# A change to a kernel

A Trainium2 kernel in Tile. Each change is traced through the code before it is run; then its result is given, and at the end why.

## The inputs

From the reference program:

~~~python
D_MODEL = 1024
BATCH = 1
SEQ = 1024
DEPTH = 1
HEAD_DIM = 64
BRANCH_WIDTH = D_MODEL // 2
A_GROUPS = ((128, 1), (512, 4), (2048, 16))
A_HEADS = BRANCH_WIDTH // HEAD_DIM
B_HEADS = BRANCH_WIDTH // HEAD_DIM
B_KV_HEADS = B_HEADS // 4
M_HEADS = 4
M_HEAD_DIM = BRANCH_WIDTH // M_HEADS
N_MEM = 256
GRID_W = 64
ROPE_THETA = 10000.0
Q_BLOCK = 128
NORM_EPS = 1e-6
NEG_INF = -1e30
N_BRANCHES = 3
A_QKV = 3 * len(A_GROUPS) * A_HEADS * HEAD_DIM
B_Q = B_HEADS * HEAD_DIM
B_KV = B_KV_HEADS * HEAD_DIM
M_Q = M_HEADS * M_HEAD_DIM
SPLIT_SIZES = (A_QKV, B_Q, B_KV, B_KV, M_Q, BRANCH_WIDTH, BRANCH_WIDTH, BRANCH_WIDTH, N_BRANCHES * D_MODEL)
IN_WIDTH = A_QKV + B_Q + 2 * B_KV + M_Q + 3 * BRANCH_WIDTH + N_BRANCHES * D_MODEL
kernel_name = 'hybrid_dilated_axial_memory_block'
_drawn_inputs = setup_inputs
def setup_inputs(seed: int = 0) -> dict:
    key = jax.random.key(seed)
    ks = jax.random.split(key, 16)
    nrm = jax.random.normal
    f32 = jnp.float32
    return {
        'x': nrm(ks[0], (BATCH, SEQ, D_MODEL), f32),
        'mem': nrm(ks[1], (BATCH, N_MEM, D_MODEL), f32),
        'g_pre': 1.0 + 0.05 * nrm(ks[2], (DEPTH, D_MODEL), f32),
        'w_in': nrm(ks[3], (DEPTH, D_MODEL, IN_WIDTH), f32) * D_MODEL ** -0.5,
        'b_merge': 0.1 * nrm(ks[4], (DEPTH, N_BRANCHES * D_MODEL), f32),
        'q_norm': 1.0 + 0.05 * nrm(ks[5], (DEPTH, HEAD_DIM), f32),
        'k_norm': 1.0 + 0.05 * nrm(ks[6], (DEPTH, HEAD_DIM), f32),
        'g_mem': 1.0 + 0.05 * nrm(ks[7], (DEPTH, D_MODEL), f32),
        'w_mem_kv': nrm(ks[8], (DEPTH, D_MODEL, 2 * M_Q), f32) * D_MODEL ** -0.5,
        'w_br_a': nrm(ks[9], (DEPTH, BRANCH_WIDTH, D_MODEL), f32) * BRANCH_WIDTH ** -0.5,
        'w_br_b': nrm(ks[10], (DEPTH, BRANCH_WIDTH, D_MODEL), f32) * BRANCH_WIDTH ** -0.5,
        'w_br_m': nrm(ks[11], (DEPTH, BRANCH_WIDTH, D_MODEL), f32) * BRANCH_WIDTH ** -0.5,
        'w_out': nrm(ks[12], (DEPTH, D_MODEL, D_MODEL), f32) * D_MODEL ** -0.5,
        'g_post': 1.0 + 0.05 * nrm(ks[13], (DEPTH, D_MODEL), f32),
    }
def setup_inputs(seed=0):
    import zlib
    import numpy as np
    out = dict(_drawn_inputs(seed))
    spreads = {}
    factors = {'q_norm': 10.486, 'k_norm': 3.782, 'g_mem': 8.0, 'w_br_a': 5.11}
    for name, (base, spread) in spreads.items():
        noise = np.random.default_rng([zlib.crc32(name.encode()), seed]).standard_normal(out[name].shape)
        drawn = base * np.exp(spread * noise) if base else spread * noise
        out[name] = __import__('jax').numpy.asarray(drawn.astype(out[name].dtype))
    for name, factor in factors.items():
        out[name] = (out[name] * factor).astype(out[name].dtype)
    return out
~~~

## The kernel

This version passes the check below. Parts that the changes do not touch are left out, as marked.

~~~python
from contextlib import ExitStack
import numpy as np
import concourse.bass as bass
import concourse.tile as tile
from concourse import mybir
from concourse._compat import with_exitstack
F32 = mybir.dt.float32
R = mybir.dt.float32r
AF = mybir.ActivationFunctionType
OP = mybir.AluOpType
AX = mybir.AxisListType
D = 1024
S = 1024
NT = 8
P = 128
EPS = 1e-6
HD = 64
DIL = (1, 4, 16)
C_ID, C_GP, C_GM, C_BM, C_END = 0, 130, 138, 146, 426
B_COS, B_SIN, B_QN, B_QS, B_KN, B_KS = 0, 512, 170, 234, 298, 362
M_SCALE = 128 ** -0.5
def key_blocks(g):
    if g == 2:
        return [(c, 128) for c in range(0, S, 128)]
    L = S // DIL[g]
    out = []
    for c0 in range(0, S, L):
        out.append((c0, 64))
        out += [(c0 + o, 128) for o in range(64, L - 64, 128)]
        out.append((c0 + L - 64, 64))
    return out
def window(g, T):
    if g == 2:
        return T * 128, T * 128 + 128, 256
    L = S // DIL[g]
    c0 = (T * 128) // L * L
    lo = max(T * 128 - 64, c0)
    hi = min(T * 128 + 192, c0 + L)
    return lo, hi, lo - (T * 128 - 64)
@with_exitstack
def block(ctx: ExitStack, tc: tile.TileContext, x, xT, memT, cst, msk, bcst, tabA, gpost,
          wu, wb, wmem, wbr, wout, out):
    nc = tc.nc
    V, A, G, PE = nc.vector, nc.scalar, nc.gpsimd, nc.tensor
    const = ctx.enter_context(tc.tile_pool(name="const", bufs=1))
    hp = ctx.enter_context(tc.tile_pool(name="hp", bufs=16))
    wp = ctx.enter_context(tc.tile_pool(name="wp", bufs=2))
    ps = ctx.enter_context(tc.tile_pool(name="ps", bufs=1, space=bass.MemoryType.PSUM))
    dram = ctx.enter_context(tc.tile_pool(name="dram", bufs=1, space=bass.MemoryType.DRAM))
    def psd():
        return ps.tile([P, 512], F32, name="d", tag="d", bufs=2)
    bank = {}
    def phase_psum(name, s2=0, s1=0, t=0, o=0):
        assert 2 * s2 + s1 + t + o <= 6
        bank["n"] = (s2, s1, t, o)
        bank["pool"] = tc.tile_pool(name=name, bufs=1, space=bass.MemoryType.PSUM, reuse_waits="tile")
        bank["p"] = bank["pool"].__enter__()
    def end_psum():
        bank["pool"].__exit__(None, None, None)
    def pss():
        return bank["p"].tile([P, 2, 512], F32, name="sc", tag="s2", bufs=bank["n"][0])
    def pss1():
        return bank["p"].tile([P, 512], F32, name="s1", tag="s1", bufs=bank["n"][1])
    def pst():
        return bank["p"].tile([P, 4, 128], F32, name="tr", tag="t", bufs=bank["n"][2])
    def pso():
        return bank["p"].tile([P, 512], F32, name="ov", tag="o", bufs=bank["n"][3])
    phase_psum("ps_m", s1=3, t=2, o=1)
    cs = const.tile([P, C_END], F32, name="cs")
    nc.sync.dma_start(cs, cst)
    ident = cs[:, C_ID:C_ID + 128]
    ones = const.tile([P, 1], F32, name="ones")
    V.memset(ones, 1.0)
    mhalf = const.tile([P, 16], F32, name="mhalf")
    V.memset(mhalf, -0.5)
    rb = const.tile([P, S], F32, name="rb")
    rcol = const.tile([P, NT], F32, name="rcol")
    nrcol = const.tile([P, NT], F32, name="nrcol")
    rsq = const.tile([P, NT], F32, name="rsq")
    hbm = const.tile([P, 24], F32, name="hbm")
    V.tensor_scalar(hbm, cs[:, C_BM:C_BM + 24], 0.5, None, op0=OP.mult)
    def split(dst_h, dst_l, src):
        A.activation(dst_h, src, AF.Copy)
        V.tensor_tensor(dst_l, src, dst_h.bitcast(F32), op=OP.subtract)
    extra = []
    def load_w(src, n=1024):
        if extra:
            extra.append(extra.pop(0))
        raw = (extra[0] if extra else wp).tile([P, 1024], F32, name="wr", bufs=WR)
        nc.sync.dma_start(raw[:, :n], src)
        wh = wp.tile([P, 1024], R, name="wh")
        wl = wp.tile([P, 1024], R, name="wl")
        split(wh[:, :n], wl[:, :n], raw[:, :n])
        k = n // 128
        return (wh[:, :n].rearrange("p (k f) -> p k f", k=k),
                wl[:, :n].rearrange("p (k f) -> p k f", k=k))
    def passes(out_ps, terms):
        n = len(terms)
        for i, (a, b) in enumerate(terms):
            PE.matmul(out_ps, a, b, start=i == 0, stop=i == n - 1)
    def rstd_of(dst, ssq, n, post=None):
        G.tensor_scalar(dst, ssq, 1.0 / n, EPS, op0=OP.mult, op1=OP.add)
        w = dst.shape[-1]
        G.tensor_tensor(dst, dst, mhalf[:, :w], op=OP.pow)
        if post is not None:
            G.tensor_scalar(dst, dst, post, None, op0=OP.mult)
    ctx.enter_context(tc.manual_schedule(engines={mybir.EngineType.PE}))
    hh = [hp.tile([P, S], R, name=f"hh{k}", tag="big") for k in range(8)]
    hl = [hp.tile([P, S], R, name=f"hl{k}", tag="big") for k in range(8)]
    def dense(w, half, dst):
        wh, wl = w
        t = slice(half * 512, half * 512 + 512)
        for k in range(8):
            PE.matmul(dst, wh[:, k, :], hh[k][:, t], start=k == 0, stop=False)
            yield 216
            PE.matmul(dst, wh[:, k, :], hl[k][:, t], start=False, stop=False)
            yield 216
            PE.matmul(dst, wl[:, k, :], hh[k][:, t], start=False, stop=k == 7)
            yield 216
# ... lines 120 to 122 left out
    def prepare(n):
        if n == len(queue) and n in early and n not in ready:
            ready[n] = early[n]()
        if n < len(queue) and n not in ready:
            ready[n] = queue[n][0]()
    done = [0]
    def run_items(count):
        for _ in range(count):
            n = done[0]
            prepare(n)
            prepare(n + 1)
            yield from queue[n][1](ready.pop(n))
            done[0] += 1
    def cost_items(count):
        return sum(q[2] for q in queue[done[0]:done[0] + count])
    def weave(count, att=None, att_cost=0.0, lead=1.0, prio=ATT_PRIO):
# ... lines 139 to 142 left out
        while live_d or live_a:
            if live_d and (not live_a or a / att_cost >= min(1.0, d / dc * lead)):
                try:
                    d += next(dg)
# ... lines 147 to 155 left out
    UNIT = 48 * 216.0
    def add_unit(src, evac):
        def gen(w):
            for half in range(2):
                p = psd()
                yield from dense(w, half, p)
                evac(half, p)
        queue.append((lambda: load_w(src), gen, UNIT))
    fp = {}
    thd = dram.tile([24, P, S], F32, name="thd")
    spilled = set()
    def add_filler(j):
        spilled.add(j)
        def evac(half, p):
            th = fp["p"].tile([P, 512], F32, name="fth", bufs=2)
            V.tensor_tensor(th, p, rb[:, half * 512:half * 512 + 512], op=OP.mult)
            A.activation(th, th, AF.Tanh, scale=0.5, bias=hbm[:, j:j + 1])
            nc.sync.dma_start(thd[j, :, half * 512:half * 512 + 512], th)
        add_unit(wu[U_M + j], evac)
    def add_gate(i, p_):
        def evac(half, p):
            th = fp["p"].tile([P, 512], F32, name="fth", bufs=2)
            V.tensor_tensor(th, p, rb[:, half * 512:half * 512 + 512], op=OP.mult)
            A.activation(p, th, AF.Tanh, scale=0.5)
            V.scalar_tensor_tensor(th, p, 1.0, th, op0=OP.add, op1=OP.mult)
            nc.sync.dma_start(g2d[i, p_, :, half * 512:half * 512 + 512], th)
        add_unit(wu[U_G + 4 * i + p_], evac)
    g2d = dram.tile([3, 4, P, S], F32, name="g2d")
    od = dram.tile([3, 4, P, S], F32, name="od")
    lbd = dram.tile([8, S], F32, name="lbd")
    rld = dram.tile([8, S], F32, name="rld")
    std = dram.tile([4, 2, 3, 2, S], F32, name="std")
    wgd = dram.tile([4, 2, 3, S], F32, name="wgd")
    tsd = dram.tile([4, 4, P, 2, 512], F32, name="tsd")
    def pool(name, side="left"):
        p = tc.tile_pool(name=name, bufs=1, side=side, reuse_waits="tile")
        return p, p.__enter__()
    def close(p):
        p.__exit__(None, None, None)
# ... lines 195 to 198 left out
    KS = kvl.tile([P, 2, S], R, name="KS")
    VS = kvl.tile([P, NT, 2, 64], F32, name="VS")
    kmh = ml.tile([P, 4, 256], R, name="kmh")
    kml = ml.tile([P, 4, 256], R, name="kml")
    vmh = ml.tile([P, 2, 4, 128], R, name="vmh")
    vml = ml.tile([P, 2, 4, 128], R, name="vml")
    xk = [st.tile([P, S], F32, name=f"xk{k}") for k in range(8)]
    acc = st.tile([P, S], F32, name="acc")
    def cols_of(col, acc, n):
        p = pst()
        for T in range(n):
            PE.transpose(p[:, T, :], acc[:, T * 128:T * 128 + 128], ident)
        V.tensor_reduce(col, p[:, :n], axis=AX.X, op=OP.add)
    def rows_of(col, n):
        p = pst()
        for T in range(n):
            PE.transpose(p[:, T, :], col[:, T:T + 1].to_broadcast([P, 128]), ident)
        return p[:, :n].rearrange("p a b -> p (a b)")
    def x_tile(k):
        g = cs[:, C_GP + k:C_GP + k + 1]
        for e in range(2):
            t = slice(e * 512, e * 512 + 512)
            A.activation(hh[k][:, t], xk[k][:, t], AF.Copy, scale=g)
            V.scalar_tensor_tensor(hl[k][:, t], xk[k][:, t], g, hh[k][:, t].bitcast(F32), op0=OP.mult, op1=OP.subtract)
    def x_sq(k):
        if k == 0:
            A.activation(acc, xk[k], AF.Square)
        else:
            A.activation(xk[k], xk[k], AF.Square)
            V.tensor_tensor(acc, acc, xk[k], op=OP.add)
    def fetch_wb(c0):
        raws = []
        for i in range(2):
            raw = wp.tile([P, 1024], F32, name="wr", bufs=WR)
            raws.append(raw.rearrange("p (k f) -> p k f", k=4))
        return raws, mb.tile([P, 8, 256], R, name="wbh"), mb.tile([P, 8, 256], R, name="wbl")
    def load_wb(c0):
        raws, th, tl = fetch_wb(c0)
        for i in range(2):
            nc.sync.dma_start(raws[i], wb[:, 4 * i:4 * i + 4, c0:c0 + 256])
            split(th[:, 4 * i:4 * i + 4], tl[:, 4 * i:4 * i + 4], raws[i])
        return th, tl
    def proj_tok(w, T, dst):
        th, tl = w
        t = slice(T * 128, T * 128 + 128)
        for k in range(8):
            PE.matmul(dst, hh[k][:, t], th[:, k], start=k == 0, stop=False)
            yield 109
            PE.matmul(dst, hl[k][:, t], th[:, k], start=False, stop=False)
            yield 109
            PE.matmul(dst, hh[k][:, t], tl[:, k], start=False, stop=k == 7)
            yield 109
    def qk_norm_rope(p, nh, T, Ct, St, post, dst):
        w = nh * 64
        t1 = mb.tile([P, 256], F32, name="t1b", bufs=2)
        t2 = mb.tile([P, 256], F32, name="t2b", bufs=2)
        A.activation(t2[:, :w], p[:, :w], AF.Square)
        ss = mb.tile([P, 4], F32, name="ssb", bufs=2)
# ... lines 257 to 270 left out
    def k_norm(p, T):
# ... lines 272 to 274 left out
        ss = st.tile([P, 2, 2], F32, name="kss", bufs=4)
# ... lines 276 to 287 left out
    def kv_out(n, kn):
        tp = pst()
        for t in range(2):
            PE.transpose(tp[:, t, :], kn[:, t].rearrange("p a b -> p (a b)"), ident)
        kd = KS[:, :, n * 256:n * 256 + 256]
        for kv in range(2):
            src = tp[kv * 64:kv * 64 + 64, 0:2, :].rearrange("p t q -> p (t q)")
            A.activation(kd[0:64, kv], src, AF.Copy)
            if kv:
                A.activation(kd[64:128, kv], src, AF.Copy)
            V.tensor_tensor(kd[64:128, kv], src, kd[kv * 64:kv * 64 + 64, kv].bitcast(F32), op=OP.subtract)
    def kv_proj():
        banks = [pss1(), pss1(), pss1(), pso()]
        th, tl = wkv
        for k in range(8):
            if k == 7:
                rstd_cols()
            for T in range(NT):
                dst = banks[T // 2][:, T % 2 * 256:T % 2 * 256 + 256]
                t = slice(T * 128, T * 128 + 128)
                for i, (a, b) in enumerate([(hh[k][:, t], th[:, k]), (hl[k][:, t], th[:, k]), (hh[k][:, t], tl[:, k])]):
                    PE.matmul(dst, a, b, start=k == 0 and T % 2 == 0 and i == 0, stop=k == 7 and T % 2 == 1 and i == 2)
        return banks
    def rstd_cols():
        for i in range(2):
            cols_of(rcol[:, 4 * i:4 * i + 4], acc[:, i * 512:i * 512 + 512], 4)
        rstd_of(rcol, rcol, D)
        G.tensor_tensor(rsq, rcol, rcol, op=OP.mult)
        G.tensor_scalar(rsq, rsq, 1.0 / HD, None, op0=OP.mult)
        fp["rstd"] = G.tensor_scalar(nrcol, rcol, -1.0, None, op0=OP.mult)
    mh, mlo, mm, part, kns = [], [], [], [], []
    def mem_prep(c):
        if c == 0:
            mm.extend(st.tile([P, 256], F32, name=f"macc{i}") for i in range(2))
        mh.append(st.tile([P, 4, 256], R, name=f"mh{c}", tag=f"xk{2 + c}"))
        mlo.append(st.tile([P, 4, 256], R, name=f"ml{c}", tag=f"xk{4 + c}"))
# ... lines 324 to 332 left out
    def kn_mult(n):
        t1, ss = part[n]
        kn = st.tile([P, 2, 2, 64], F32, name="kn", bufs=4)
        kns.append(kn)
        V.tensor_tensor(kn, t1, ss[:, :, :, None].to_broadcast([P, 2, 2, 64]), op=OP.mult)
        for t in range(2):
            T = 2 * n + t
            vv = banks[n].rearrange("q (t h d) -> q t h d", t=2, h=4)[:, t, 2:4]
            r = rcol[:, T:T + 1]
            A.activation(VS[:, T], vv, AF.Copy, scale=r)
    def kv_gen(banks):
        def src(n):
            return banks[n].rearrange("q (t h d) -> q t h d", t=2, h=4)[:, :, 0:2], 2 * n
        for i in range(2):
            kt.append(st.tile([P, 4, 2, 2, 64], F32, name=f"kt{i}", tag=f"xk{6 + i}"))
# ... lines 348 to 358 left out
    def b_q(c, w):
        for T in range(NT):
            p = psd() if T % 2 else pss1()
            yield from proj_tok(w, T, p[:, 0:256])
            qk_norm_rope(p, 4, T, tabs["Cq"], tabs["Sq"], -0.125, QN[T][:, 4 * c:4 * c + 4])
    PROJ = 8 * 24 * 109.0
    raws, *wkv = fetch_wb(512)
    def load_wkv(i):
        nc.sync.dma_start(raws[i // 2][:, i % 2 * 2:i % 2 * 2 + 2], wb[:, 2 * i:2 * i + 2, 512:768])
    def split_wkv(i):
        split(wkv[0][:, 2 * i:2 * i + 2], wkv[1][:, 2 * i:2 * i + 2], raws[i // 2][:, i % 2 * 2:i % 2 * 2 + 2])
# ... lines 370 to 375 left out
    bt = st.tile([P, 1024], F32, name="bt")
    nc.sync.dma_start(bt, bcst)
    ET = mybir.EngineType
# ... lines 379 to 381 left out
    for nm in ("Ck", "Sk", "Cq", "Sq"):
        tabs[nm] = (st if nm[1] == "k" else mb).tile([P, NT, 64], F32, name=nm)
    def table(nm, src, gv, E):
        E.tensor_tensor(tabs[nm], bt[:, src:src + 512].rearrange("p (t d) -> p t d", t=NT),
                        cs[:, gv:gv + 64][:, None, :].to_broadcast([P, NT, 64]), op=OP.mult)
# ... lines 387 to 401 left out
    for c in range(2):
        t = st.tile([P, 4, 256], F32, name=f"mt{c}", tag=f"xk{c}")
# ... lines 404 to 414 left out
    def mem_norm_a():
        mm.append(st.tile([P, 2], F32, name="col"))
        cols_of(mm[2], mm[0], 2)
        with tc.high_priority(offset=200):
            rstd_of(mm[2], mm[2], D)
    def mem_norm_b():
        mm.append(st.tile([P, 256], F32, name="mbc"))
        V.tensor_copy(mm[3], rows_of(mm[2], 2))
    def kv_prep(u):
        raw = wp.tile([P, 1024], F32, name="wr", bufs=WR)
        nc.sync.dma_start(raw, wmem[u])
        wh = wp.tile([P, 1024], R, name="wh")
        wl = wp.tile([P, 1024], R, name="wl")
        A.activation(wh, raw, AF.Copy)
        V.tensor_tensor(wl, raw, wh.bitcast(F32), op=OP.subtract)
        return wh.rearrange("p (k f) -> p k f", k=8), wl.rearrange("p (k f) -> p k f", k=8)
    def kv_evac(u, p):
        t = st.tile([P, 256], F32, name="kvt", bufs=2)
        V.scalar_tensor_tensor(t, p[:, 0:256], -M_SCALE if u < 4 else 1.0, mm[3], op0=OP.mult, op1=OP.mult)
        if u < 4:
            split(kmh[:, u], kml[:, u], t)
        else:
            def tail():
                tp = pst()
                for j in range(2):
                    PE.transpose(tp[:, j, :], t[:, j * 128:j * 128 + 128], ident)
                split(vmh[:, :, u - 4, :], vml[:, :, u - 4, :], tp[:, 0:2, :])
            late.append(tail)
    def add_kv(u):
        def gen(w):
            wh, wl = w
            p = psd()
            for k in range(8):
                if u == 0 and k == MN_A:
                    mem_norm_a()
                if u == 0 and k == MN_B:
                    mem_norm_b()
                for i, (a, b) in enumerate([(wh[:, k, :], mh[k // 4][:, k % 4]), (wh[:, k, :], mlo[k // 4][:, k % 4]), (wl[:, k, :], mh[k // 4][:, k % 4])]):
                    PE.matmul(p[:, 0:256], a, b, start=k == 0 and i == 0, stop=k == 7 and i == 2)
                    yield 109
                if u and k == KV_K and late:
                    late.pop()()
            kv_evac(u, p)
        queue.append((lambda: kv_prep(u), gen, 24 * 109.0))
    MQ = {}
    def mq_unit(h):
        def evac(half, p):
            if half == 0:
                MQ[h] = (mt_.tile([P, S], R, name="mqh", bufs=1), mt_.tile([P, S], R, name="mql", bufs=1))
            qh, ql = MQ[h]
            t = slice(half * 512, half * 512 + 512)
            split(qh[:, t], ql[:, t], p)
            if late:
                late.pop()()
        add_unit(wu[U_MQ + h], evac)
    for u in range(8):
        add_kv(u)
    mq_unit(0)
    weave(8)
    close(startp)
    qp, ql_ = pool("qn")
    QN = [ql_.tile([P, 8, 64], F32, name=f"qn{T}") for T in range(NT)]
    mtp, mt_ = pool("mt")
    fp["p"] = mt_
    def m_att(h):
        qh, ql = MQ[h]
        for _ in range(4):
            yield 250
        st = {}
        def scores(n):
            sv = pss1().rearrange("p (t k) -> p t k", t=2)
            nm = mt_.tile([P, 2], F32, name="mnm", bufs=3)
            l = mt_.tile([P, 2], F32, name="mls", bufs=3)
            pm = mt_.tile([P, 2, 256], F32, name="pm", bufs=2)
            for j in range(2):
                t = slice((2 * n + j) * 128, (2 * n + j) * 128 + 128)
                passes(sv[:, j], [(qh[:, t], kmh[:, h]), (qh[:, t], kml[:, h]), (ql[:, t], kmh[:, h])])
            V.tensor_reduce(nm, sv, axis=AX.X, op=OP.min)
            V.tensor_tensor(nm, nm, rcol[:, 2 * n:2 * n + 2], op=OP.mult)
            for j in range(2):
                A.activation(pm[:, j], sv[:, j], AF.Exp, scale=nrcol[:, 2 * n + j:2 * n + j + 1], bias=nm[:, j:j + 1],
                             accum_out=l[:, j:j + 1])
            rl = mt_.tile([P, 2], F32, name="mrl", bufs=4)
            V.reciprocal(rl, l)
            for j in range(2):
                V.tensor_scalar(pm[:, j], pm[:, j], rl[:, j:j + 1], None, op0=OP.mult)
            st[n] = pm
        def trans(n):
            pm = st[n]
            tp = pst().rearrange("p (k t) q -> p k t q", k=2)
            for kt in range(2):
                for j in range(2):
                    PE.transpose(tp[:, kt, j, :], pm[:, j, kt * 128:kt * 128 + 128], ident)
            ph = mt_.tile([P, 2, 256], R, name="mph", bufs=2)
            pl = mt_.tile([P, 2, 256], R, name="mpl", bufs=2)
            split(ph, pl, tp.rearrange("p k t q -> p k (t q)"))
            st[n] = (ph, pl)
        def pv(n):
            ph, pl = st.pop(n)
            o = pso()
            terms = []
            for kt in range(2):
                terms += [(vmh[:, kt, h], ph[:, kt]), (vmh[:, kt, h], pl[:, kt]), (vml[:, kt, h], ph[:, kt])]
            passes(o[:, 0:256], terms)
            om = mt_.tile([P, 256], F32, name="om", bufs=2)
            A.activation(om, o[:, 0:256], AF.Copy)
            nc.sync.dma_start(od[2, h, :, n * 256:n * 256 + 256], om)
        for n in range(7):
            if n < 4:
                scores(n)
            yield 654
            if 0 <= n - 2 < 4:
                trans(n - 2)
            yield 436
            if 0 <= n - 3 < 4:
                pv(n - 3)
            yield 654
    M_COST = 1000.0 + 7 * (654 * 2 + 436.0)
    queue.append((lambda: load_wb(0), lambda w: b_q(0, w), PROJ))
    mq_unit(1)
    queue.append((lambda: load_wb(256), lambda w: b_q(1, w), PROJ))
    mq_unit(2)
    mq_unit(3)
    add_gate(2, 2)
    early[len(queue)] = lambda: load_w(wu[U_G + 11])
    weave(1)
    weave(2, m_att(0), M_COST, 1.2)
    weave(2, m_att(1), M_COST, 1.2)
    weave(1, m_att(2), M_COST, 1.0)
    weave(1, m_att(3), M_COST, 1.0)
    close(mtp)
    close(mbp)
    close(mlp)
    end_psum()
    phase_psum("ps_b", s1=2, t=3, o=1)
    with tc.tile_pool(name="ba", bufs=1, reuse_waits="tile") as ba:
        fp["p"] = ba
        QQ = {}
        def q_prep(T):
            if T:
                QQ[T] = (ba.tile([P, 8, 128], R, name="QH", bufs=2), ba.tile([P, 8, 128], R, name="QL", bufs=2))
            QH, QL = [v.rearrange("p (j e) q -> p e j q", e=2) for v in QQ[T]]
            tp = pst()
            for j in range(4):
                PE.transpose(tp[:, j, :], QN[T][:, 2 * j:2 * j + 2].rearrange("p a b -> p (a b)"), ident)
            for e in range(2):
                a, b = slice(e * 64, e * 64 + 64), slice(64 - e * 64, 128 - e * 64)
                A.activation(QH[a, e], tp[a], AF.Copy)
                A.activation(QH[b, e], tp[a], AF.Copy)
            for e in range(2):
                a = slice(e * 64, e * 64 + 64)
                V.tensor_tensor(QL[0:64, e], tp[a], QH[a, e].bitcast(F32), op=OP.subtract)
        KB = ba.tile([P, 2, S], R, name="KB")
        QQ[0] = (ba.tile([P, 8, 128], R, name="QH", bufs=2), ba.tile([P, 8, 128], R, name="QL", bufs=2))
        lh = ba.tile([P, 512], R, name="blh")
        ll = ba.tile([P, 512], R, name="bll")
        lsum = [ba.tile([P, 512], F32, name=f"bl{i}") for i in range(2)]
        one = ba.tile([P, 1], R, name="one")
        nmt = [ba.tile([P, 68], F32, name=f"bnm{i}") for i in range(2)]
        def b_const():
            G.tensor_scalar(KB[64:68], ones[64:68, :, None].to_broadcast([4, 2, S]), -1.0, None, op0=OP.mult)
            G.tensor_copy(KB[0:64], KS[0:64].bitcast(F32))
            G.tensor_copy(one, ones)
            for t in nmt:
                V.memset(t, 0.0)
        half = [slice(0, 512), slice(512, 1024)]
        def token_block(k):
            tb = [ba.tile([P, 512], F32, name=f"tb{j}", bufs=1) for j in range(4)]
            def whole(dst, i, e):
                return lambda: V.tensor_tensor(dst, hh[i][:, half[e]].bitcast(F32), hl[i][:, half[e]].bitcast(F32), op=OP.add)
            def sub(dst, x, y):
                return lambda: V.tensor_tensor(dst, x, y, op=OP.subtract)
            def store(j, src):
                def fn():
                    h = ba.tile([P, 512], R, name="tbh", bufs=2)
                    l = ba.tile([P, 512], R, name="tbl", bufs=2)
                    split(h, l, src)
                    for x, part in enumerate((h, l)):
                        nc.sync.dma_start(tsd[j, k, :, x], part.bitcast(F32))
                return fn
            b11, b12, b22, b21 = tb
            return [whole(b12, k, 1), whole(b11, k, 0), sub(b11, b12, b11), store(0, b11),
                    whole(b22, k + 4, 1), sub(b12, b22, b12), store(2, b12),
                    sub(b22, b22, b11), store(1, b22), whole(b21, k + 4, 0), sub(b21, b21, b22), store(3, b21)]
        def b_att():
            st = {}
            blocks = []
            def row_max(i, x):
                T, kv = divmod(i, 2)
                j, c = divmod(x, 2)
                if x == 0:
                    st[i] = dict(n=ba.tile([P, 4, 2], F32, name="bn2", bufs=2))
                QH, _ = QQ[T]
                s = pst().rearrange("p a b -> p (a b)")
                PE.matmul(s, QH[:, kv * 4 + j], KS[:, kv, c * 512:c * 512 + 512], start=True, stop=True)
                fp["last"] = V.tensor_reduce(st[i]["n"][:, j, c:c + 1], s, axis=AX.X, op=OP.min)
                if x == 7:
                    V.tensor_tensor(nmt[i % 2][:, 64:68], st[i]["n"][:, :, 0], st[i]["n"][:, :, 1], op=OP.min)
            def shift(i):
                T, kv = divmod(i, 2)
                tp = pst()
                PE.transpose(tp[0:68, 0, :], nmt[i % 2], ident)
                V.tensor_tensor(QQ[T][1][64:68, 4 * kv:4 * kv + 4], tp[64:68, 0:1, :].to_broadcast([4, 4, 128]),
                                ident[64:68, 64:68, None].to_broadcast([4, 4, 128]), op=OP.mult)
            def scores(i, kt):
                T, kv = divmod(i, 2)
                d = st[i]
                QH, QL = QQ[T]
                s = pss1()
                t, h = slice(kt * 128, kt * 128 + 128), slice(4 * kv, 4 * kv + 4)
                PE.matmul(s, KS[:, kv, t], QH[:, h], start=True, stop=False)
                PE.matmul(s, KB[0:68, kv, t], QL[0:68, h], start=False, stop=True)
                pp = ba.tile([P, 512], F32, name="bp", bufs=BP)
                A.activation(pp, s, AF.Exp, scale=-1.0)
                if kt == 1:
                    G.tensor_tensor(lsum[i % 2], d[0], pp, op=OP.add)
                elif kt > 1:
                    G.tensor_tensor(lsum[i % 2], lsum[i % 2], pp, op=OP.add)
                d[kt] = pp
            def pv(i):
                T, kv = divmod(i, 2)
                d = st[i]
                o = pso()
                for kt in range(NT):
                    e = kt % 2
                    PE.matmul(o[e * 64:e * 64 + 64], VS[:, kt, kv], d.pop(kt), start=kt < 2, stop=kt >= NT - 2)
                d["ob"] = ba.tile([64, 512], F32, name="obt", bufs=2)
                A.activation(d["ob"], o[64:128], AF.Copy)
                V.tensor_tensor(d["ob"], d["ob"], o[0:64], op=OP.add)
                split(lh, ll, lsum[i % 2])
            def final(i):
                T, kv = divmod(i, 2)
                d = st.pop(i)
                lt = pst().rearrange("p a b -> p (a b)")[0:1]
                passes(lt, [(one, x) for x in (lh, ll)])
                lr = ba.tile([1, 512], F32, name="blr", bufs=2)
                A.activation(lr, lt, AF.Copy)
                nc.sync.dma_start(lbd[4 * kv:4 * kv + 4, T * 128:T * 128 + 128], lr.rearrange("p (j q) -> p j q", j=4))
                ob = d["ob"]
                for j in range(4):
                    h = kv * 4 + j
                    nc.sync.dma_start(od[1, h // 2, (h % 2) * 64:(h % 2) * 64 + 64, T * 128:T * 128 + 128],
                                      ob[:, j * 128:j * 128 + 128])
            b_const()
            q_prep(0)
            yield 436
            for _ in range(6):
                yield 300
            for n in range(128 + LAG_F + 8):
                if n < 128:
                    i, x = divmod(n, 8)
                    row_max(i, x)
                    if n in (16, 40, 64, 88):
                        blocks += token_block((n - 16) // 24)
                    if blocks and 2 <= x <= 6:
                        with tc.issue_after(fp["last"].ins):
                            blocks.pop(0)()
                    yield 216
                    if i % 2 and i < 15 and x == 4:
                        q_prep((i + 1) // 2)
                        yield 436
                else:
                    yield END_PAD
                if n % 8 == LAG_S % 8 and 0 <= n - LAG_S < 128:
                    shift((n - LAG_S) // 8)
                    yield 109
                m = n - LAG_T
                if m < 0:
                    yield START_PAD
                elif m < 128:
                    scores(*divmod(m, 8))
                    yield 432
                m = n - LAG_P
                if 0 <= m < 128 and m % 8 == 7:
                    pv(m // 8)
                    yield 8 * 432
                m = n - LAG_F
                if m >= 0 and m % 8 == 7 and m < 128:
                    final(m // 8)
                    yield 432
        B_COST = 128 * 1080.0 + 16 * (218 + 432 + 109) + 1800 + LAG_T * START_PAD + (LAG_F + 8) * END_PAD
        ng = 0
        for i in (2, 1, 0):
            for p_ in range(4):
                if (i, p_) not in ((2, 0), (2, 1), (2, 2)) + GATES_A:
                    add_gate(i, p_)
                    ng += 1
        for j in FILL_B:
            add_filler(j)
            ng += 1
        early[len(queue)] = lambda: load_w(wu[2])
        weave(ng, b_att(), B_COST, B_LEAD, B_PRIO)
        rl = ba.tile([P, 64], F32, name="rl")
        nc.sync.dma_start(rl, lbd.rearrange("h (a b) -> (h a) b", b=64))
        V.reciprocal(rl, rl)
        nc.sync.dma_start(rld.rearrange("h (a b) -> (h a) b", b=64), rl)
    close(qp)
    close(kvp)
    end_psum()
    phase_psum("ps_a", s1=4, t=2)
    pss1()
    cbp, cb = pool("cb", "right")
    abp, ab = pool("ab")
    with tc.tile_pool(name="aa", bufs=1, reuse_waits="tile") as aa:
        fp["p"] = aa
        mask = aa.tile([P, 384], F32, name="mask")
        nc.sync.dma_start(mask, msk)
        tab = aa.tile([P, 2, S], F32, name="tab")
        nc.sync.dma_start(tab, tabA)
        vd = aa.tile([P, 2, 4, 2, 64], F32, name="vda")
        G.memset(vd, 0.0)
        V.tensor_tensor(tab[:, 0], tab[:, 0], rb, op=OP.mult)
        G.tensor_tensor(tab[:, 1], tab[:, 1], rb, op=OP.mult)
        def half_of(ap, half, g):
            if g == 0:
                return ap[:, half * 512:half * 512 + 512]
            n = S // DIL[g] // 2
            return ap.rearrange("p (r u) -> p r u", r=DIL[g])[:, :, half * n:half * n + n]
        def classes(ap, g):
            return ap if g == 0 else ap.rearrange("p (u r) -> p r u", r=DIL[g])
        OPS = {}
        def rope_half(o, half, p, scale, g):
            t = slice(half * 512, half * 512 + 512)
            t1 = ab.tile([P, 512], F32, name="t1a", bufs=3)
            t2 = ab.tile([P, 512], F32, name="t2a", bufs=3)
            cos, sin = tab[:, 0, t], tab[:, 1, t]
            def mult(out, x, y):
                if scale is None:
                    return V.tensor_tensor(out, x, y, op=OP.mult)
                return V.scalar_tensor_tensor(out, x, scale, y, op0=OP.mult, op1=OP.mult)
            for a in range(4):
                i, j = slice(32 * a, 32 * a + 32), slice(32 * (a ^ 1), 32 * (a ^ 1) + 32)
                mult(t2[i], p[j], sin[j])
            fp["last"] = mult(t1, p, cos)
            G.tensor_tensor(half_of(o, half, g), classes(t1, g), classes(t2, g), op=OP.add)
        def add_a(p_, g):
            base = (p_ * 3 + g) * 3
            d = OPS[p_, g] = {}
            def qk_evac(name, scale):
                def evac(half, p):
                    if half == 0:
                        d[name] = ab.tile([P, S], F32, name=f"a{name}", bufs=2)
                    rope_half(d[name], half, p, scale, g)
                return evac
            def v_evac(half, p):
                if half == 0:
                    d["vt"] = aa.tile([P, S], F32, name="vta", bufs=1)
                vt = d["vt"]
                n = S // DIL[g]
                rv = rb[:, half * 512:half * 512 + 512]
                if g == 0:
                    dst = vt[:, half * 512:half * 512 + 512]
                else:
                    r = DIL[g]
                    dst = vt.rearrange("p (r u) -> p r u", r=r)[:, :, half * (n // 2):(half + 1) * (n // 2)]
                    p, rv = [v.rearrange("p (u r) -> p r u", r=r) for v in (p, rv)]
                fp["last"] = V.tensor_tensor(dst, p, rv, op=OP.mult)
                if half == 1 and g < 2:
                    for h in range(2):
                        hs = slice(h * 64, h * 64 + 64)
                        for e in range(2):
                            src = vt[hs].rearrange("p (r u) -> p r u", r=DIL[g])[:, :, e * (n - 64):e * (n - 64) + 64]
                            G.tensor_copy(vd[hs, e, :DIL[g], h], src)
            units = [(base, qk_evac("q", -0.125)), (base + 1, qk_evac("k", None)), (base + 2, v_evac)]
            for u, evac in units if base else units[::-1]:
                add_unit(wu[u], evac)
        def item(p_, g):
            blocks = key_blocks(g)
            d, st, raws = {}, {}, {}
            full = [i for i, b in enumerate(blocks) if b[1] == 128]
            part = [i for i, b in enumerate(blocks) if b[1] == 64]
            order = full + part
            pos = {b: i for i, b in enumerate(order)}
            def values(i0):
                if i0 == 0:
                    d["vs"] = aa.tile([P, 12, 2, 64], F32, name="avs", bufs=1)
                vs, vt = d["vs"], d["ops"]["vt"]
                grp = order[i0:i0 + 4]
                tp = pst()
                for j, b in enumerate(grp):
                    c, m = blocks[b]
                    if m == 128:
                        src = vt[:, c:c + m]
                    else:
                        src = vd[:, int(c % (S // DIL[g]) > 0), c // (S // DIL[g])].rearrange("p z u -> p (z u)")
                    PE.transpose(tp[:, j, :], src, ident)
                n = len(grp)
                A.activation(vs[:, i0:i0 + n].rearrange("p b h d -> p b (h d)"), tp[:, :n], AF.Copy)
            def blocks_of(T):
                lo, hi, _ = window(g, T)
                return [(i, c - lo, m) for i, (c, m) in enumerate(blocks) if lo <= c < hi]
            def scores(b):
                if b == 0:
                    d["ops"] = OPS.pop((p_, g))
                    d["lx"] = aa.tile([P, 2, NT], F32, name="lxa", bufs=2)
                    d["sts"] = cb.tile([P, 2, 2, NT], F32, name="sts", bufs=2)
                qa, ka = d["ops"]["q"], d["ops"]["k"]
                for j in range(4):
                    T = 4 * b + j
                    lo, hi, _ = window(g, T)
                    n = hi - lo
                    if j % 2 == 0:
                        banks = [pss1(), pss1()]
                    raws[T] = [x[:, j % 2 * 256:j % 2 * 256 + n] for x in banks]
                    for h in range(2):
                        hs = slice(h * 64, h * 64 + 64)
                        PE.matmul(raws[T][h], qa[hs, T * 128:T * 128 + 128], ka[hs, lo:hi], start=True, stop=True)
            def soft(T):
                lo, hi, mo = window(g, T)
                n = hi - lo
                sts, lx, sv = d["sts"], d["lx"], raws.pop(T)
                pr = aa.tile([P, 576], F32, name="pra", bufs=5)
                for h in range(2):
                    src = pr[:, h * n:h * n + n]
                    bias = sts[:, h, 0, T:T + 1]
                    moved = n == 192 and (h == 0) == (blocks_of(T)[0][2] == 64)
                    raw = pr[:, 384:576] if moved else src
                    fp["last"] = V.tensor_tensor_reduce(raw, sv[h], mask[:, mo:mo + n], 1.0, 3.0e38, OP.add, OP.min, bias)
                    if moved:
                        a, c = (64, 0) if h == 0 else (0, 128)
                        A.activation(src[:, h * 64:h * 64 + 128], raw[:, a:a + 128], AF.Exp, scale=-1.0, bias=bias,
                                     accum_out=sts[:, h, 1, T:T + 1])
                        A.activation(src[:, 128 - h * 128:192 - h * 128], raw[:, c:c + 64], AF.Exp, scale=-1.0,
                                     bias=bias, accum_out=lx[:, h, T:T + 1])
                    else:
                        A.activation(src, raw, AF.Exp, scale=-1.0, bias=bias, accum_out=sts[:, h, 1, T:T + 1])
                st[T] = pr
            def trans(T):
                lo, hi, mo = window(g, T)
                n = hi - lo
                pr = st[T]
                kb = blocks_of(T)
                tp = pst()
                pp = aa.tile([P, 4, 128], F32, name="app", bufs=6)
                terms = [[], []]
                def add(slot, h, i):
                    terms[h].append((pos[i], h, pp[:, slot]))
                if n == 192:
                    f, e = [[b[0] for b in kb if b[2] == m][0] for m in (128, 64)]
                    for slot, c in enumerate((0, 256, 128)):
                        PE.transpose(tp[:, slot, :], pr[:, c:c + 128], ident)
                    for h in range(2):
                        add(h, h, f)
                        add(2, h, e)
                    k = 3
                else:
                    k = 0
                    for i, c, m in kb:
                        for h in range(2):
                            PE.transpose(tp[:, k, :], pr[:, h * n + c:h * n + c + 128], ident)
                            add(k, h, i)
                            k += 1
                A.activation(pp[:, :k], tp[:, :k], AF.Copy)
                st[T] = terms
            def pv(b):
                if b == 0:
                    d["og"] = OG[p_, g] = cb.tile([P, S], F32, name="og", bufs=4)
# ... lines 872 to 888 left out
            def stats():
# ... lines 890 to 898 left out
                sr = cb.tile([32, 128], F32, name="sr", bufs=1)
# ... lines 900 to 927 left out
        def joined(*pieces):
            pieces = [x for x in pieces if x]
            return (lambda: [fn() for fn, _ in pieces]), sum(c for _, c in pieces)
        def plan(it, pre, nxt):
            out = []
            def combining(T):
                if todo and T == STEP_T[-len(todo)]:
                    with tc.issue_after(fp["last"].ins):
                        todo.pop(0)()
            def ready():
                if pre and pre["key"][1] == 2:
                    todo.extend(combine(pre["key"][0], [OG.pop((pre["key"][0], x)) for x in range(3)]))
            if it and not pre:
                out.append(it["scores"][0])
            for T in range(NT if it else 4):
                if T == 2 and pre:
                    out += [(lambda: None, 300.0), pre["stats"]]
                if it and 4 <= T < 4 + len(it["values"]):
                    out += [(lambda: None, 300.0), it["values"][T - 4]]
                if it:
# ... lines 948 to 954 left out
                if T == 3:
                    out.append(joined(pre and pre["pv"][1], it and it["scores"][1]))
                    if pre and it:
                        out.append((ready, 0.0))
                if T == 7:
                    out.append(joined(it["pv"][0], nxt and nxt["scores"][0]))
            return out
        def run(pieces):
            for fn, cost in pieces:
                yield cost
                fn()
        OG = {}
        def combine(p_, ogs):
            c = {}
            wgt = [None] * 3
            def load(g):
                wgt[g] = (ab if p_ < 3 else cb).tile([P, S], F32, name="wgt", bufs=3 if p_ < 3 else 1)
                for h in range(2):
                    nc.sync.dma_start(wgt[g][h * 64:h * 64 + 64], wgd[p_, h, g:g + 1].to_broadcast([64, S]))
            def fetch():
                c["t"] = cb.tile([P, 3, 2, 16], F32, name="cpt", bufs=1)
                for h in range(2):
                    nc.sync.dma_start(c["t"][h * 64:h * 64 + 64], std[p_, h].rearrange("g s (i e) -> i g s e", e=16))
            def weights():
                cpt = c["t"]
                mn = cb.tile([P, 16], F32, name="cmn", bufs=2)
                V.tensor_tensor(mn, cpt[:, 0, 0], cpt[:, 1, 0], op=OP.min)
                V.tensor_tensor(mn, mn, cpt[:, 2, 0], op=OP.min)
                eg = cb.tile([P, 3, 16], F32, name="ceg", bufs=1)
                V.tensor_tensor(eg, cpt[:, :, 0], mn[:, None, :].to_broadcast([P, 3, 16]), op=OP.subtract)
                A.activation(eg, eg, AF.Exp, scale=-1.0)
                dn = cb.tile([P, 3, 16], F32, name="cdn", bufs=1)
                V.tensor_tensor(dn, eg, cpt[:, :, 1], op=OP.mult)
                ds_ = cb.tile([P, 16], F32, name="cds", bufs=2)
# ... lines 989 to 996 left out
            def weigh(g):
                wv = wgt[g].rearrange("p (b a) -> p a b", b=16)
                ogv = ogs[g].rearrange("p (a b) -> p a b", b=16)
                V.tensor_tensor(ogv, ogv, wv, op=OP.mult)
                if g < 2 and p_ == 3:
                    load(g + 1)
                if g:
                    G.tensor_tensor(ogs[0], ogs[0], ogs[g], op=OP.add)
                if g == 2:
                    nc.sync.dma_start(od[0, p_], ogs[0])
# ... lines 1007 to 1009 left out
        BL = {n: {} for n in range(len(pairs))}
        def load_pair(n, u):
            BL[n][u] = wp.tile([P, 1024], F32, name="wr", bufs=WR)
            nc.sync.dma_start(BL[n][u], wu[U_M + pairs[n][u]])
        def own_blocks(n):
            wh = wp.tile([P, 1024], R, name="wh")
            wl = wp.tile([P, 1024], R, name="wl")
            split(wh, wl, BL[n][0])
            for j in range(2):
                BL[n][("A11", "A12")[j]] = wh[:, half[j]], wl[:, half[j]]
        half = [slice(0, 512), slice(512, 1024)]
        def first_blocks():
            load_pair(0, 0)
            load_pair(0, 1)
            own_blocks(0)
        TB, WHOLE = {}, {}
        def token_tiles(nm, tiles):
            for t in tiles:
                k = len(TB.setdefault(nm, []))
                WHOLE[nm, k] = t
                TB[nm].append([t[:, half[x]] for x in range(2)])
        def load_block(nm, ks=None):
            for k in ks or range(len(TB[nm])):
                src = tsd[int(nm[1]) - 1, k]
                if (nm, k) in WHOLE:
                    nc.sync.dma_start(WHOLE[nm, k].bitcast(F32), src.rearrange("p x t -> p (x t)"))
                else:
                    for x in range(2):
                        nc.sync.dma_start(TB[nm][k][x].bitcast(F32), src[:, x])
        todo = []
        STEP_T = (4, 6, 0, 2, 5)
# ... lines 1041 to 1045 left out
        for n in range(len(seq)):
# ... lines 1047 to 1053 left out
            if last:
                token_tiles("T2", [ab.tile([P, S], R, name="wgt", bufs=3) for k in range(3)])
                spare = [ab.tile([P, 512], R, name=f"t{j}a", bufs=3) for j in (1, 2) for k in range(3)]
                TB["T2"].append(spare[0:2])
                TB["T3"] = [spare[2:4], spare[4:6]]
                token_tiles("T3", [ab.tile([P, S], R, name=f"a{c}", bufs=2) for c in "qk"])
# ... lines 1060 to 1072 left out
    SF = [sr.tile([P, 512], F32, name=f"sf{j}") for j in range(4)]
    token_tiles("T1", [ab.tile([P, S], R, name=f"a{c}", bufs=2) for c in "qk"])
    token_tiles("T1", [t1l.tile([P, S], R, name=f"T1{k}") for k in (2, 3)])
# ... lines 1076 to 1079 left out
    PRODUCTS = (("A11", "B11"), ("A12", "B21"), ("S2", "T2"), ("S3", "T3"), ("S4", "B22"), ("S1", "T1"), ("A22", "T4"))
    last = len(pairs) - 1
    def part(n, j):
        return BL[n][j // 2][:, half[j % 2]]
    def weight_sum(n, j):
        u, v, op = {1: (part(n, 2), part(n, 3), OP.add), 2: (SF[0], part(n, 0), OP.subtract),
                    3: (part(n, 0), part(n, 2), OP.subtract), 4: (part(n, 1), SF[1], OP.subtract)}[j]
        G.tensor_tensor(SF[j - 1], u, v, op=op)
    def block_of(n, nm):
        src = part(n, 3) if nm == "A22" else SF[int(nm[1]) - 1]
        t = sr.tile([P, 2, 512], R, name="ch", bufs=5)
        split(t[:, 0], t[:, 1], src)
        BL[n][nm] = t[:, 0], t[:, 1]
    def nth(n, i):
        return PRODUCTS[{4: 6, 5: 4, 6: 5}.get(i, i) if n == last else i]
    def prod(n, i):
        an, bn = nth(n, i)
        dst = pss1()
        ah, al = [v.rearrange("p (k f) -> p k f", k=4) for v in BL[n][an]]
        passes(dst, [t for k in range(4) for t in (
            (ah[:, k], TB[bn][k][0]), (ah[:, k], TB[bn][k][1]), (al[:, k], TB[bn][k][0]))])
        return dst
    p1, v, y, w = [sr.tile([P, 512], F32, name=f"sp{j}") for j in range(4)]
    def add(dst, x, z):
        V.tensor_tensor(dst, x, z, op=OP.add)
    def gate_out(n, u, t, x, z):
        r = sr.tile([P, 512], F32, name="rs", bufs=2)
        j = pairs[n][u]
        add(r, x, z)
        V.tensor_tensor(r, r, rb[:, half[t]], op=OP.mult)
        return lambda: (A.activation(r, r, AF.Tanh, scale=0.5, bias=hbm[:, j:j + 1]),
                        nc.scalar.dma_start(thd[j, :, half[t]], r))
# ... lines 1112 to 1128 left out
    GG = {}
    def g_load(i, k):
        ot = pre["p"].tile([P, S], F32, name="ot", bufs=4)
        nc.sync.dma_start(ot, od[i, k])
        gt = pre["p"].tile([P, S], F32, name="gt", bufs=2)
        nc.sync.dma_start(gt, g2d[i, k])
        GG[i, k] = [ot, gt]
    def r_load(k):
        rt = my.tile([P, S], F32, name="raw", bufs=2)
        for h in range(2):
            nc.sync.dma_start(rt[h * 64:h * 64 + 64], rld[2 * k + h:2 * k + h + 1].to_broadcast([64, S]))
        GG[1, k].append(rt)
    def g_mult(i, k):
        ot, gt = GG[i, k][:2]
        V.scalar_tensor_tensor(ot, ot, 0.5, gt, op0=OP.mult, op1=OP.mult)
        if i == 1:
            V.tensor_tensor(ot, ot, GG[i, k][2], op=OP.mult)
    def g_split(i, k, t):
        b = k + 4 * (i == 1)
        split(hh[b][:, t], hl[b][:, t], GG[i, k][0][:, t])
    YW = {}
    steps = [(n, i, f) for n, i in enumerate((2, 1, 0)) for f in range(8)]
    def y_load(m):
        if m < len(steps):
            _, i, f = steps[m]
            YW[m] = wp.tile([P, 1024], F32, name="wr", bufs=WR)
            nc.sync.dma_start(YW[m][:, 0:512], wbr[i, f])
    def y_split(m):
        if m < len(steps):
            t = wp.tile([P, 1024], R, name="wh")
            split(t[:, 0:512], t[:, 512:1024], YW[m][:, 0:512])
            YW[m] = [t[:, 512 * x:512 * x + 512].rearrange("p (k f) -> p k f", k=4) for x in range(2)]
    pre = {}
    com = combine(3, [OG.pop((3, x)) for x in range(3)])
    COM = {(0, 0): 0, (1, 1): 1, (2, 1): 2, (3, 1): 3, (4, 1): 4}
    def slot(n, i):
        first = n == 0
        if not first and i == 1 and n < last:
            load_pair(n + 1, 1)
        if i == 6 and n + 1 < last:
            load_pair(n + 2, 0)
        todo_ = (("S2",), ("S3", "A22"), ("S4",), ("S1",)) if first else (("A22",), ("S4",), ("S1",))
# ... lines 1171 to 1213 left out
    before = None
# ... lines 1215 to 1232 left out
    wo += [(mg.tile([P, D], R, name=f"woh{k}"), mg.tile([P, D], R, name=f"wol{k}")) for k in range(4, 8)]
    raws, THS = {}, {}
    def th_load(m):
        if m < len(steps):
            _, i, f = steps[m]
            THS[m] = my.tile([P, S], F32, name="th", bufs=3)
            nc.sync.dma_start(THS[m], thd[8 * i + f])
    def wo_load(k):
        raws[k] = my.tile([P, D], F32, name="raw", bufs=2)
        nc.sync.dma_start(raws[k], wout[k])
    def y_unit(m):
        n, i, f = steps[m]
        wh, wl = YW.pop(m)
        s = pss()
        for h in half:
            terms = []
            for k in range(4):
                gh, gl = [x[k + 4 * (i == 1)][:, h] for x in (hh, hl)]
                terms += [(wh[:, k], gh), (wh[:, k], gl), (wl[:, k], gh)]
            passes(s[:, int(h.start > 0)], terms)
        return s
    def y_evac(m, s):
        n, i, f = steps[m]
        sv = s.rearrange("p a b -> p (a b)")
        th = THS.pop(m)
        if n == 0:
            accs[f] = mg.tile([P, S], F32, name=f"acc{f}")
            V.scalar_tensor_tensor(accs[f], th, 1.0, sv, op0=OP.add, op1=OP.mult)
        else:
            V.scalar_tensor_tensor(th, th, 1.0, sv, op0=OP.add, op1=OP.mult)
            G.tensor_tensor(accs[f], accs[f], th, op=OP.add)
# ... lines 1264 to 1266 left out
    for m, (n, i, f) in enumerate(steps):
# ... lines 1268 to 1281 left out
        if n < 2:
            if f - 1 in (0, 1, 3, 5):
                g_mult(j, f // 2)
            if f - 2 in (0, 1, 3, 5):
                g_split(j, (f - 1) // 2, slice(0, S))
        if m >= 15 and m < 23:
            wo_load(m - 15)
        if n == 2:
# ... lines 1290 to 1294 left out
    gp = fo.tile([P, D], F32, name="gp")
    nc.sync.dma_start(gp, gpost)
    prep = pre["pp"]
    for T in range(NT):
        t = slice(T * 128, T * 128 + 128)
        ah = wp.tile([P, 8, 128], R, name="wh")
        al = wp.tile([P, 8, 128], R, name="wl")
# ... lines 1302 to 1320 left out
        xt = fo.tile([P, D], F32, name="xt", bufs=1)
        nc.sync.dma_start(xt, x[t, :])
        res = fo.tile([P, D], F32, name="res", bufs=2)
        ss = fo.tile([P, 4], F32, name="fss", bufs=2)
# ... lines 1325 to 1330 left out
        else:
            sq = fo.tile([P, 512], F32, name="fsq", bufs=1)
# ... lines 1333 to 1348 left out
START_PAD, END_PAD = 700, 300
MN_A, MN_B = 0, 7
KV_K = 5
WR, KV_STEP, RB_WAIT, KN_PAD = 2, 700, 1500, 2800.0
LAG_S, LAG_T, LAG_P, LAG_F = 10, 12, 14, 15
BP = 12
B_LEAD, B_PRIO = 1.0, 120
G_AT = 4
ATT_PRIO = 120
LA_T, LA_P = 2, 3
FILL_B = (16, 17)
GATES_A = ((0, 1), (0, 2), (0, 3))
U_G = 36
U_MQ = 48
U_M = 52
# ... lines 1364 to 1372 left out
    def unit(cols):
        return w[:, cols].reshape(8, P, 128).transpose(1, 0, 2)
# ... lines 1375 to 1408 left out
    def angles(pos, dr):
        half = dr // 2
        inv = np.power(f(10000.0), -np.arange(half, dtype=f) * f(2.0) / f(dr))
        a = pos.astype(f)[:, None] * inv[None, :]
        return np.cos(a), np.sin(a)
# ... lines 1414 to 1435 left out
_ORDER = ['x', 'xT', 'memT', 'cst', 'msk', 'bcst', 'tabA', 'gpost', 'wu', 'wb', 'wmem', 'wbr', 'wout']
def kernel(**inputs):
# ... lines 1438 to 1443 left out
    for n in _ORDER:
        a = np.ascontiguousarray(arr[n])
        arrays[f"in_{n}"] = a
        args.append(nc.dram_tensor(f"in_{n}", a.shape, mybir.dt.from_np(a.dtype), kind="ExternalInput").ap())
    args.append(nc.dram_tensor("out_0", (S, D), F32, kind="ExternalOutput").ap())
# ... lines 1449 to 1453 left out
~~~

## The check

Each version is built for the chip and then run in the instruction-level simulator with its race detector on. The run must end, and the outputs must be finite and agree with the reference within bounds. A version can fail by a data race, a semaphore race, a deadlock, NaN or inf, wrong values, a read of memory that it has not written, or a refusal by the build. The simulator fills memory that was never written with NaN and refuses most reads of bytes that still belong to an earlier tile. Tile gives a tile its slot at its first write; tiles of one tag take their slots in the order in which the code first writes them, while other ready work may be reordered; a deadlock over slots is found when the kernel is built. The race detector takes semaphore waits and drains, with what follows from them, as order. Queue order serves between TensorE's matmuls and transposes, except in the row-tile case below; on another engine it does not order a compute instruction's write after an earlier compute instruction's read, whatever the distance. It also counts as data races, when nothing orders them, two engines on one PSUM bank and 32-partition quadrant, reads included; two matmuls from different row tiles of one tiling mode into one bank and quadrant; and two Pool instructions in which different Q7 cores both read or both write the same 16 partitions, the cores being counted from each operand's start partition. A wait on an engine's compute instruction covers its earlier compute instructions. Most reads of SBUF or PSUM bytes last written under another tensor's name are refused, padding included.

## Change 1, to the kernel above

~~~diff
--- before.py
+++ after.py
@@ -664,9 +664,9 @@
                 if n < 128:
                     i, x = divmod(n, 8)
                     row_max(i, x)
-                    if n in (16, 40, 64, 88):
-                        blocks += token_block((n - 16) // 24)
-                    if blocks and 2 <= x <= 6:
+                    if n in (8, 38, 68, 98):
+                        blocks += token_block((n - 8) // 30)
+                    if blocks and x in (0, 1, 3):
                         with tc.issue_after(fp["last"].ins):
                             blocks.pop(0)()
                     yield 216
~~~

### Trace

1. The diff has one hunk, inside `b_att`.
 - The admission points of `token_block(k)` move from `n in (16, 40, 64, 88)` to `n in (8, 38, 68, 98)`, and the index becomes `(n - 8) // 30`.
 - The pop condition goes from `blocks and 2 <= x <= 6` to `blocks and x in (0, 1, 3)`.
 - Touched indirectly are the tags `tb0`..`tb3` (one slot each), `tbh` and `tbl` (two slots each), and the DRAM tile `tsd[j, k]`. No PSUM bank, shape or hand-written semaphore changes.

2. Index of the blocks. `(8-8)//30 = 0`, `(38-8)//30 = 1`, `(68-8)//30 = 2`, `(98-8)//30 = 3`. Each k from 0 to 3 is still made once, so the `hh[k]`, `hl[k]`, `hh[k+4]` and `hl[k+4]` operands are the intended ones. The index is sound.

3. Contents of a block. The returned list has twelve closures:
 - 0 `whole(b12, k, 1)`, 1 `whole(b11, k, 0)`, 2 `sub(b11, b12, b11)`, 3 `store(0, b11)`;
 - 4 `whole(b22, k + 4, 1)`, 5 `sub(b12, b22, b12)`, 6 `store(2, b12)`, 7 `sub(b22, b22, b11)`, 8 `store(1, b22)`;
 - 9 `whole(b21, k + 4, 0)`, 10 `sub(b21, b21, b22)`, 11 `store(3, b21)`.
 Four blocks need 48 pops. The old rate was five pops per eight trips. The new rate is three.

4. First block by hand. At n=8, x=0: the list is filled and popped in the same trip. Pops fall at 8, 9, 11, 16, 17, 19, 24, 25, 27, 32, 33, 35, which is twelve. The list is empty before n=38.

5. Middle blocks. n=38 has x=6, so the first pop is at 40: 40, 41, 43, 48, 49, 51, 56, 57, 59, 64, 65, 67. The list is empty at 68. n=68 has x=4, so pops are at 72, 73, 75, 80, 81, 83, 88, 89, 91, 96, 97, 99. The twelfth comes at 99, after block 3 is appended at 98.

6. Does that overlap at 98 spoil the single-slot `tb` tags? `token_block(3)` calls `ba.tile` at 98, but a slot is taken at first write. `pop(0)` is first in, first out, so `store(3, b21)` of k=2 at 99 precedes the first write of k=3 at 104. The new tile waits for the old tile's readers through Tile's dependencies. The overlap is harmless.

7. Last block. Its pops are at 104, 105, 107, 112, 113, 115, 120, 121, 123: nine. The next trip with x=0 would be n=128, but popping sits under `if n < 128:`. Is there a later drain? The `else` arm only does `yield END_PAD`. What follows in each trip is `shift`, `scores`, `pv` and `final`, none of which uses `blocks`, and `blocks = []` is local to `b_att`. Closures 9, 10 and 11 of k=3 are therefore never run. For comparison, the old last block popped at 90..94, 98..102, 106 and 107, all twelve.

8. What those closures owe. Closure 11 holds `nc.sync.dma_start(tsd[j, k, :, x], part.bitcast(F32))` with j=3, k=3 and x=0, 1. No other printed line writes `tsd`. So `tsd[3, 3]`, 128 partitions by 2 by 512 fp32, remains unwritten. The `b21` tile of k=3 is never written or read.

9. Is `tsd[3, 3]` read? `load_block` uses `src = tsd[int(nm[1]) - 1, k]`, so the name "T4" reads `tsd[3, k]`. `PRODUCTS` contains `("A22", "T4")`, and `prod` passes `TB[bn][k][0]` and `TB[bn][k][1]` for k in range(4), so k=3 of T4 is an operand. The actual call that loads T4 is among the left-out lines, but this is the only printed route from `tsd` to T4. The DMA would take bytes that no instruction wrote, and the simulator holds NaN there.

10. The remaining places. `issue_after(fp["last"].ins)` still follows `row_max`, which sets `fp["last"]` in that same trip, so x=0 has a valid anchor. At n=8 `hh` and `hl` are already operands of the projections, and the closures only read them. The `tensor_tensor` operands are whole 128-partition SBUF tiles, starting in one quadrant, so the Trainium skill's hang condition for VectorE inputs in different quadrants is not met.

11. Weighing. The single fault is certain on every schedule: 45 of 48 closures run, and `tsd[3, 3]` is never written before T4's load of it. The first thing met should be that read of unwritten DRAM. NaN is the second candidate for how it is reported. The forecast is a failure by a read of memory that was never written.

Verdict before the run: it reads memory that it has not written, or goes out of bounds (chance of passing: 3 in 100).

### Result

The version produced NaN or inf.

~~~text
NonfiniteError: tsd_109 has 65536 nan elements, 100%
~~~

## Trying a fix

Steps 7 to 9 found this fault: the run names `tsd_109`, and its 65536 elements are 128 by 512, the shape of one `src[:, x]` half read by `load_block`, every element NaN. The repair tried here supplies 48 pops before n=128, against 45 now.

~~~diff
--- before.py
+++ after.py
@@ -667,5 +667,5 @@
                     if n in (8, 38, 68, 98):
                         blocks += token_block((n - 8) // 30)
-                    if blocks and x in (0, 1, 3):
+                    if blocks and x in (0, 1, 3, 5):
                         with tc.issue_after(fp["last"].ins):
                             blocks.pop(0)()
~~~

With four pops per eight trips and unchanged admissions, the four blocks end at n=29, 61, 91 and 121, twelve closures each, so `store(3, b21)` of k=3 runs and `tsd[3, 3]` is written. No block overlaps the next one. No tile or slot is added, and x=5 lies in the range that the passing version popped in. The remaining risk is a schedule-dependent fault that the NaN hid, which seems small. Chance of passing: 94 in 100.

The patched version passed the check.

The pass bears out that the missing pops were the fault, and the patch cures it: all 48 closures now run, the last at n=121. It adds no ordering rule. It keeps the admissions at 8, 38, 68 and 98 and gives up the three-pop spacing, as x=5 joins 0, 1 and 3. The printed code shows no other place to mend. The run does not show which `tsd` block was read; the patched version was not run on a chip.

## Why change 1 failed

The deciding rule comes from the code: a closure put in `blocks` runs only if a trip before n=128 pops it. Before the change, five pops per eight trips from an admission at 88 emptied the list by 107. By the code a chip would be harmed too: the k=3 part of the T4 operand of `("A22", "T4")` would be whatever DRAM held (not run; the call that loads T4 is left out).

The trace in hindsight. The mechanism in the trace was right, but the report came under another heading. Step 11 expected "that read of unwritten DRAM" to be met first and NaN only as "the second candidate", and the verdict followed it; the run reported NaN instead.

Step 7 decided it and holds: nine pops for the last block, then none once `if n < 128:` fails. Its figures for the old last block, 90 to 94, 98 to 102, 106 and 107, agree with the code.

Step 9 rested on a left-out call for T4. The message supports a read of unwritten `tsd` without naming the block, and the patched version, which differs only in popping at x=5 as well, passed.

To carry over. When a change alters when work enters a hand-drained list or which trips pop it, count pops from the last admission to the loop's end against the list's length, and find who reads what the undrained entries would have written.
